# A change to a kernel

A Trainium2 kernel in Tile for eight cores. Each change is traced through the code before it is run; then its result is given, and at the end why.

## The inputs

From the reference program:

~~~python
D_MODEL = 1024
BATCH = 1
SEQ = 1024
DEPTH = 2
N_META = 16
EXPAND = 2
D_INNER = EXPAND * D_MODEL
BLOCK = 128
ROPE_THETA = 10000.0
EPS = 1e-6
NEG_INF = -1e30
MLA_HEADS = 8
MLA_Q_RANK = 384
MLA_KV_RANK = 256
MLA_NOPE = 128
MLA_ROPE = 64
MLA_QK = MLA_NOPE + MLA_ROPE
MLA_V = 128
MLA_WIDTH = MLA_HEADS * MLA_V
SWA_HEADS = 8
SWA_KV_HEADS = 2
SWA_REP = SWA_HEADS // SWA_KV_HEADS
SWA_HEAD_DIM = 128
SWA_WINDOW = 128
SWA_WIDTH = SWA_HEADS * SWA_HEAD_DIM
SWA_KV_WIDTH = SWA_KV_HEADS * SWA_HEAD_DIM
LRU_WIDTH = D_INNER
LRU_BLOCKS = 16
LRU_BLOCK_DIM = LRU_WIDTH // LRU_BLOCKS
LRU_C = 8.0
CONV_WIDTH = 4
CONV_PAD_LEFT = 2
CONV_PAD_RIGHT = 1
EVEN_SPLITS = (MLA_Q_RANK, MLA_KV_RANK, MLA_ROPE, SWA_WIDTH, SWA_KV_WIDTH, SWA_KV_WIDTH, D_INNER)
EVEN_IN = MLA_Q_RANK + MLA_KV_RANK + MLA_ROPE + SWA_WIDTH + 2 * SWA_KV_WIDTH + D_INNER
ODD_SPLITS = (LRU_WIDTH, D_INNER)
ODD_IN = LRU_WIDTH + D_INNER
N_EVEN = (DEPTH + 1) // 2
N_ODD = DEPTH // 2
~~~

The reference program's inputs, by name, type and shape, before any split over the cores:

~~~text
x: bfloat16 [1, 1024, 1024]
meta_tokens: bfloat16 [16, 1024]
norm_g: bfloat16 [2, 1024]
even_w_in: bfloat16 [1, 1024, 4288]
mla_g_q_lat: bfloat16 [1, 384]
mla_g_kv_lat: bfloat16 [1, 256]
mla_w_uq: bfloat16 [1, 384, 8, 192]
mla_w_ukv: bfloat16 [1, 256, 8, 256]
mla_g_qn: bfloat16 [1, 192]
mla_g_kn: bfloat16 [1, 192]
swa_g_qn: bfloat16 [1, 128]
swa_g_kn: bfloat16 [1, 128]
swa_sink: bfloat16 [1, 8]
even_w_out: bfloat16 [1, 2048, 1024]
odd_w_in: bfloat16 [1, 1024, 4096]
lru_conv_w: bfloat16 [1, 4, 2048]
lru_conv_b: bfloat16 [1, 2048]
lru_w_a: bfloat16 [1, 2, 16, 128, 128]
lru_b_a: bfloat16 [1, 2, 2048]
lru_w_x: bfloat16 [1, 2, 16, 128, 128]
lru_b_x: bfloat16 [1, 2, 2048]
lru_lambda: bfloat16 [1, 2, 2048]
odd_w_out: bfloat16 [1, 2048, 1024]
~~~

## The kernel

This version passes the check below. Parts that the changes do not touch are left out, as marked.

~~~python
import numpy as np
import concourse.bass as bass
from concourse import mybir
from concourse.replica_groups import PhysicalAddress, get_dma_mask_from_physical, logical_to_physical_core_id
BF = mybir.dt.bfloat16
FP = mybir.dt.float32
HF = mybir.dt.float16
ACT = mybir.ActivationFunctionType
ALU = mybir.AluOpType
AX = mybir.AxisListType
W8 = ("core_a", "core_b", "hbm")
GROUPS = [list(range(8))]
T = 1040
EPS = 1e-6
def input_shard_spec():
    return {
        "x": (None, W8, None),
        "mla_w_uq": (None, None, W8, None),
        "mla_w_ukv": (None, None, W8, None),
        "swa_sink": (None, W8),
        "lru_conv_w": (None, None, W8),
        "lru_conv_b": (None, W8),
# ... lines 23 to 30 left out
    def cs(dim):
        inv = (10000.0 ** (-np.arange(0, dim, 2, dtype=np.float32) / dim)).astype(np.float32)
        ang = pos[:, None] * inv[None, :]
        return np.cos(ang).astype(np.float32).T, np.sin(ang).astype(np.float32).T
# ... lines 35 to 69 left out
def kernel(tc, ins, outs):
    nc = tc.nc
    import contextlib
    te, ve, se, gp, sy = nc.tensor, nc.vector, nc.scalar, nc.gpsimd, nc.sync
# ... lines 74 to 79 left out
    def after(dma, ins_):
        tc.add_manual_dep(
            dma.ins, ins_.ins.name,
            mybir.DependencyInfo(mybir.DependencyClass.Sync, mybir.DependencyReason.DATA), reason="pace")
    LNEXP = "natural_log_exp_and_others"
    with contextlib.ExitStack() as es:
        cst = es.enter_context(tc.sbuf_pool(name="cst", bufs=1))
        esp = contextlib.ExitStack()
        psS = esp.enter_context(tc.tile_pool(name="psS", bufs=1, space=bass.MemoryType.PSUM))
        esa = contextlib.ExitStack()
        psA = esa.enter_context(tc.tile_pool(name="psA", bufs=1, space=bass.MemoryType.PSUM))
        def ph(shape=(128, 512), dt=FP, name="h"):
            return psA.tile(list(shape), dt, name=name, tag="h", bufs=6)
        def psw(shape, dt=FP, name="sw"):
            return psS.tile(shape, dt, name=name, tag="sw", bufs=1)
        def psm(shape, dt=FP, name="sm"):
            return psS.tile(shape, dt, name=name, tag="sm", bufs=1)
        es0 = contextlib.ExitStack()
        p0 = es0.enter_context(tc.sbuf_pool(name="p0", bufs=1))
        E = mybir.EngineType
        esm = contextlib.ExitStack()
        esm.enter_context(tc.manual_schedule(engines={E.PE, E.Activation, E.DVE}))
        R_, M_ = slice(0, 1024), slice(1024, 1040)
# ... lines 103 to 105 left out
        xt = cst.tile([128, 1024], BF, name="xt")
        xm = p0.tile([16, 1024], BF, name="xm", tag="th", bufs=2)
        xm2 = cst.tile([2, 1024], BF, name="xm2")
        con = cst.tile([128, con_np.shape[1]], BF, name="con")
        rowsg = cst.tile([16, 128], BF, name="rowsg")
        rows0 = cst.tile([32, 128], BF, name="rows0")
        rows1 = cst.tile([64, 128], BF, name="rows1")
        g0b = p0.tile([128, 1024], BF, name="g0b", tag="qraw")
        wrm = p0.tile([128, 512], BF, name="wrm", tag="warm")
        ve.memset(wrm[:], 0.0)
        ve.memset(rows0[:], 0.0)
        epsc = cst.tile([128, 1], FP, name="epsc")
        ve.memset(epsc[:], EPS)
        epsc2 = cst.tile([1, 1], FP, name="epsc2")
        gp.memset(rows1[:], 0.0)
        sy.dma_start(out=xt[:], in_=ins["x"][0])
        se.dma_start(out=xm[:], in_=ins["meta_tokens"][:, :])
        sy.dma_start(out=con[:, 0:576], in_=con_d[:, 0:576])
        se.dma_start(out=g0b[:], in_=ins["norm_g"][0:1, :].to_broadcast([128, 1024]))
        conh0 = con[:, 0:320].bitcast(HF)
        identh, onesh, perm64 = conh0[:, 0:128], conh0[:, 128:256], conh0[:, 256:320]
        identb, onesb = con[:, 320:448], con[:, 448:576]
# ... lines 128 to 131 left out
        GQL, GKL, GKR, SGK, SGQ = 0, 3, 5, 6, 7
        GQN, GQR, GKN = 0, 1, 2
        CW, CB, BA, BX, LAM = 4, 12, 14, 18, 22
        def row0(r, src, n=1, w=128):
            se.dma_start(out=rows0[r:r + n, 0:w], in_=src)
        def row1(r, src, n=1, lo=0, hi=128):
            sy.dma_start(out=rows1[r:r + n, lo:hi], in_=src)
        w_sp = p0.tile([128, 8, 1216], BF, name="w_sp", tag="A")
# ... lines 140 to 143 left out
        w_q = p0.tile([128, 8, 128], BF, name="w_q")
# ... lines 145 to 150 left out
        town = p0.tile([128, 4, 144], HF, name="town")
        sy.dma_start(out=town[:], in_=own_d[bass.ds(pid, 1)].rearrange("o p a f -> (o p) a f"))
        wps = ph(name="wps")
        def warm(n):
            for _ in range(n):
                te.matmul(wps[:], wrm[:, 0:128], wrm[:], start=True, stop=True)
        warm(14)
        def rstd(out, in_, d, tmp):
            p = in_.shape[0]
            se.activation(tmp, in_, ACT.Ln, bias=epsc[0:p, :], scale=1.0 / d)
            se.activation(out, tmp, ACT.Exp, scale=-0.5)
        zst = p0.tile([128, 1], FP, name="zst")
        zr = p0.tile([128, 1], FP, name="zr")
        zl = p0.tile([128, 1], FP, name="zl")
        mst = p0.tile([16, 1], FP, name="mst")
        mrs = p0.tile([16, 1], FP, name="mrs")
        mls = p0.tile([16, 1], FP, name="mls")
        junk = p0.tile([128, 1024], BF, name="junk", tag="mpt", bufs=3)
        junk2 = p0.tile([16, 1024], BF, name="junk2", tag="th", bufs=2)
# ... lines 170 to 174 left out
        zt = p0.tile([128, 1024], HF, name="zt", tag="mpt", bufs=3)
        zsend = p0.tile([128, 8, 128], HF, name="zsend")
        zc = p0.tile([128, 8, 144], HF, name="zc")
# ... lines 178 to 190 left out
        zall = p0.tile([128, 8, 8, 128], HF, name="zall")
        pace = p0.tile([1, 8], FP, name="pace")
        paced = []
        def nosync(a, b):
            tc.add_manual_dep(a.ins, b.ins.name,
                              mybir.DependencyInfo(mybir.DependencyClass.NoSync, mybir.DependencyReason.DATA),
                              reason="issue order")
        def gate_dma(trig):
            n = len(paced)
            m = gp.memset(pace[:, n:n + 1], 0.0)
            nosync(m, trig)
            paced.append(m)
            return m
        def coll(o, i, stream, **kw):
            with tc.collective(replica_groups=GROUPS, shared_outs=[o], sems=1, stream=stream) as cc:
                inc = cc.remote_dma_broadcast_einops(o, i, remote_sem=cc.sems[0], **kw)
                cc.wait_inc(cc.sems[0], inc, acquire=[o])
                return cc.last_trigger
        coll(zall[:], zsend[:], "s0", repeat="R p k f -> S p R k f")
        zm = p0.tile([16, 1024], HF, name="zm", tag="th", bufs=2)
# ... lines 211 to 215 left out
        def ld(o, i, a=None):
            d_ = sy.dma_start(out=o, in_=i)
            after(d_, zcopy if a is None else a)
        wuq = p0.tile([128, 3, 192], BF, name="wuq")
        ld(wuq[:], ins["mla_w_uq"][0, :, 0, :].rearrange("(k p) e -> p k e", p=128))
        wukv = p0.tile([128, 2, 256], BF, name="wukv")
        ld(wukv[:], ins["mla_w_ukv"][0, :, 0, :].rearrange("(k p) e -> p k e", p=128))
        ld(con[:, 576:], con_d[:, 576:])
        w_g = p0.tile([128, 8, 2, 128], BF, name="w_g", tag="wg")
# ... lines 225 to 237 left out
        sink = p0.tile([128, 1], BF, name="sink")
        sy.dma_start(out=sink[:], in_=ins["swa_sink"][0:1, 0:1].to_broadcast([128, 1]))
        SCQ, SKV, SKP, NA = 0, 384, 640, 768
        SKS, SVS, NB = 0, 256, 512
        sndA = p0.tile([128, NA], HF, name="sndA")
        sndB = p0.tile([128, NB], HF, name="sndB")
        met = p0.tile([128, 8, 16], HF, name="met")
        kp2 = p0.tile([128, 2, 144], HF, name="kp2")
        cols0 = cst.tile([128, 32], FP, name="cols0")
# ... lines 247 to 250 left out
        for col, nb in ((0, 3), (384, 2)):
            lp = ph([128, nb, 144], name="lp")
            lps.append(lp)
            for b in range(nb):
                for k in range(8):
                    te.matmul(lp[:, b], w_sp[:, k, col + b * 128:col + b * 128 + 128], zc[:, k],
                              start=k == 0, stop=k == 7)
            sq = p0.tile([128, nb, 144], BF, name="sq%d" % nb)
# ... lines 259 to 261 left out
        for k in range(8):
            te.matmul(pp[:], w_sp[:, k, 640:704], zc[:, k], start=k == 0, stop=k == 7)
        lst = [ph((128, 144), name="lst")[:] for _ in range(2)]
        rs = p0.tile([128, 2, 144], FP, name="lrs")
        rl = p0.tile([128, 2, 144], FP, name="lrl")
        def lat_stats(i, nb, dim):
            for b in range(nb):
                te.matmul(lst[i], onesb, lps[2 * i + 1][:, b], start=b == 0, stop=b == nb - 1)
            rstd(rs[:, i], lst[i], dim, rl[:, i])
        def lat_out(i, nb, off, mb):
            lp = lps[2 * i]
            r3 = rs[:, i:i + 1]
            ve.tensor_tensor(sndA[:, off:off + nb * 128].rearrange("p (b f) -> p b f", b=nb), lp[:, :, 0:128],
                             r3[:, :, 0:128].to_broadcast([128, nb, 128]), ALU.mult)
            return ve.tensor_tensor(met[:, mb:mb + nb], lp[:, :, 128:144],
                                    r3[:, :, 128:144].to_broadcast([128, nb, 16]), ALU.mult)
        lat_stats(0, 3, 384.0)
        psq = p0.tile([64, 144], BF, name="psq")
        se.activation(psq[:], pp[:], ACT.Square)
        lat_stats(1, 2, 256.0)
        pab = p0.tile([64, 2, 144], HF, name="pab")
        for q in range(2):
            ve.scalar_tensor_tensor(pab[:, q], pp[:], cols0[0:64, GKR:GKR + 1], town[0:64, 2 + q], ALU.mult, ALU.mult)
        pst = psw([128, 2, 144], name="pst")
        te.matmul(pst[:, 0], onesb[0:64, :], psq[:], start=True, stop=True)
        te.matmul(pst[0:64, 1], identh[0:64, 0:64], pab[:, 0], start=True, stop=False)
        te.matmul(pst[0:64, 1], perm64[0:64, :], pab[:, 1], start=False, stop=True)
        lat_out(0, 3, SCQ, 0)
# ... lines 290 to 296 left out
        latA = p0.tile([128, 8, NA], HF, name="latA")
        acopy = gate_dma(coll(latA[:], sndA[:], "s1", repeat="R p f -> S p R f"))
        ld(w_sp[:, :, 704:1216], win[:, :, 1728:2240], acopy)
        tab = p0.tile([128, 3, T], HF, name="tab", tag="C")
        ld(tab[:], tab_d[:, :, :], acopy)
        wuf = p0.tile([128, 3, 256], HF, name="wuf")
        wkf = p0.tile([128, 2, 256], HF, name="wkf")
# ... lines 304 to 311 left out
        gs = p0.tile([128, 2, T], HF, name="gs")
        CS = (slice(0, 512), slice(512, 1024))
        def gate(m, c, alloc, act=False):
            gb = alloc((128, 512), name="gb")
            for k in range(8):
                te.matmul(gb[:], w_g[:, k, m], zall[:, 4 * c:4 * c + 4, k, :], start=k == 0, stop=k == 7)
            (se.copy if act else ve.tensor_copy)(gs[:, m, CS[c]], gb[:])
        def gate_meta():
            gm = ph([128, 2, 16], name="gm")
            for m in range(2):
                for k in range(8):
                    te.matmul(gm[:, m], w_g[:, k, m], zc[:, k, 128:144], start=k == 0, stop=k == 7)
            ve.tensor_copy(gs[:, :, M_], gm[:])
        def silu(m):
            th = p0.tile([128, T], HF, name="thg", tag="th", bufs=2)
            se.activation(th[:], gs[:, m], ACT.Tanh, scale=0.5)
            ve.tensor_scalar(th[:], th[:], 1.0, 0.5, ALU.add, ALU.mult)
            ve.tensor_tensor(gs[:, m], th[:], gs[:, m], ALU.mult)
        sqq = p0.tile([128, T], BF, name="sqq", tag="th", bufs=2)
        qraw = p0.tile([128, T], HF, name="qraw", tag="qraw")
        qm = psm([128, 16], name="qm")
        for c in range(2):
            qb = ph(name="qb")
            for k in range(8):
                te.matmul(qb[:], w_q[:, k], zall[:, 4 * c:4 * c + 4, k, :], start=k == 0, stop=k == 7)
            se.activation(sqq[:, CS[c]], qb[:], ACT.Square)
            ve.tensor_scalar(qraw[:, CS[c]], qb[:], cols0[:, SGQ:SGQ + 1], None, ALU.mult)
        for k in range(8):
            te.matmul(qm[:], w_q[:, k], zc[:, k, 128:144], start=k == 0, stop=k == 7)
        se.activation(sqq[:, M_], qm[:], ACT.Square)
        ve.tensor_scalar(qraw[:, M_], qm[:], cols0[:, SGQ:SGQ + 1], None, ALU.mult)
        gate(1, 0, ph)
        gate(1, 1, ph, True)
        gate_meta()
        mq = ph([128, 3, 16], name="mq")
        def uqm(i, co):
            for k in range(3):
                te.matmul(mq[:, i], wuf[:, k, co:co + 128], met[:, k], start=k == 0, stop=k == 2)
        uqm(0, 0)
        uqm(1, 128)
        sq8 = p0.tile([128, 2, 16], BF, name="sq8")
        se.activation(sq8[:, 0], mq[:, 0], ACT.Square)
        se.activation(sq8[0:64, 1], mq[0:64, 1], ACT.Square)
        te.matmul(mq[:, 2], onesb, sq8[:, 0], start=True, stop=False)
        te.matmul(mq[:, 2], onesb[0:64, :], sq8[0:64, 1], start=False, stop=True)
        rs8 = p0.tile([128, 16], FP, name="rs8")
        rl8 = p0.tile([128, 16], FP, name="rl8")
        rstd(rs8[:], mq[:, 2], 192.0, rl8[:])
        ve.tensor_scalar(rs8[:], rs8[:], 192.0 ** -0.5, None, ALU.mult)
        def qstats(out, sqs, tiles=(8, 0, 1, 2, 3, 4, 5, 6, 7, 9)):
            for t in tiles:
                n, c, lo = (128, 8, 0) if t == 8 else (16, 8, 1024) if t == 9 else (128, t, t * 128)
                for i, (s_, pr) in enumerate(sqs):
                    te.matmul(out[0:n, c:c + 1], s_[0:pr, lo:lo + n], onesb[0:pr, 0:1],
                              start=i == 0, stop=i == len(sqs) - 1)
        def qscale(nsc, sc, ss, d):
            tmp = p0.tile(list(ss.shape), FP, name="qsl", tag="qsl", bufs=2)
            rstd(sc[:], ss[:], float(d), tmp[:])
            ve.tensor_scalar(nsc[:], sc[:], -float(d) ** -0.5, None, ALU.mult)
            ve.tensor_scalar(sc[:], sc[:], float(d) ** -0.5, None, ALU.mult)
        ssq = psw([128, 9], name="ssq")
        qstats(ssq, [(sqq, 128)])
        scq = p0.tile([128, 9], FP, name="scq")
        nscq = p0.tile([128, 9], FP, name="nscq")
        qscale(nscq, scq, ssq, 128)
        cols = cst.tile([128, 64], FP, name="cols")
        rps1 = psw([128, 64], BF, name="rps1")
        te.transpose(rps1[:], rows1[:], identb[0:64, 0:64])
        ve.tensor_copy(cols[:], rps1[:])
        mm_ = psm([128, 5, 16], name="mm_")
        ksq = p0.tile([128, T], BF, name="ksq", tag="sqt", bufs=2)
        rkb = p0.tile([128, T], FP, name="rkb", tag="D")
        k1T = p0.tile([128, T], HF, name="k1T")
        k2T = p0.tile([128, T], HF, name="k2T")
        q1T = p0.tile([128, T], HF, name="q1T")
        q2T = p0.tile([128, T], HF, name="q2T")
        sq1 = p0.tile([128, T], BF, name="sq1", tag="sqt", bufs=2)
        sq2 = p0.tile([128, T], BF, name="sq2", tag="th", bufs=2)
        tmg = p0.tile([128, T], HF, name="tmg")
        t_i = gp.tensor_scalar(tmg[:], tab[:, 2], cols[:, GQR:GQR + 1], 1.0, ALU.mult, ALU.mult)
        qab = p0.tile([128, 2, T], HF, name="qab")
        for q in range(2):
# ... lines 394 to 396 left out
        for c in range(2):
            kk = ph(name="k1p")
            k1p.append(kk)
            for k in range(2):
# ... lines 401 to 407 left out
        def uq(co, c):
            pb = ph(name="uq")
            for k in range(3):
                te.matmul(pb[:], wuf[:, k, co:co + 128],
                          latA[:, 4 * c:4 * c + 4, k * 128:k * 128 + 128], start=k == 0, stop=k == 2)
            return pb
        def q1(c):
            p_ = uq(0, c)
            ve.tensor_scalar(q1T[:, CS[c]], p_[:], cols[:, GQN:GQN + 1], None, ALU.mult)
            return p_
        def q2(c):
            p_ = uq(128, c)
            ve.tensor_tensor(q2T[:, CS[c]], p_[:], tmg[:, CS[c]], ALU.mult)
            se.activation(sq2[0:64, CS[c]], p_[0:64], ACT.Square)
        q10 = q1(0)
        for c in range(2):
            rk_ = ph(name="rkp")
            te.matmul(rk_[:], onesb, ksq[:, CS[c]], start=True, stop=False)
            te.matmul(rk_[:], selh, latA[:, 4 * c:4 * c + 4, SKP:SKP + 128], start=False, stop=True)
            se.activation(rkb[:, CS[c]], rk_[:], ACT.Ln, bias=epsc[:], scale=1.0 / 192)
        te.matmul(mm_[:, 4], onesb, ksq[:, M_], start=True, stop=False)
        te.matmul(mm_[:, 4], selh, met[:, 5], start=False, stop=True)
        se.activation(rkb[:, M_], mm_[:, 4], ACT.Ln, bias=epsc[:], scale=1.0 / 192)
        se.activation(sq1[:, CS[0]], q10[:], ACT.Square)
        spl = cst.tile([128, 4], FP, name="spl")
        ab = cst.tile([128, 4], FP, name="ab")
        bh = cst.tile([128, 8], FP, name="bh")
        ve.tensor_scalar(spl[:], cols[:, LAM:LAM + 4], -1.0, None, ALU.mult)
        ve.tensor_tensor(ab[:], spl[:], cols[:, LAM:LAM + 4], ALU.max)
        ve.scalar_tensor_tensor(q1T[:, M_], mq[:, 0], cols[:, GQN:GQN + 1], rs8[:], ALU.mult, ALU.mult)
        q8b = p0.tile([128, 16], FP, name="q8b")
        ve.tensor_tensor(q8b[:], mq[:, 1], rs8[:], ALU.mult)
        se.activation(ab[:], ab[:], ACT.Exp, scale=-1.0)
        se.activation(ab[:], ab[:], ACT.Ln, bias=1.0)
        kp = psw([128, 2, 144], name="kp")
        for b in range(2):
            for k in range(8):
                te.matmul(kp[:, b], w_sp[:, k, 704 + b * 128:704 + b * 128 + 128], zc[:, k],
                          start=k == 0, stop=k == 7)
        for c in range(2):
            se.activation(rkb[:, CS[c]], rkb[:, CS[c]], ACT.Exp, scale=-0.5)
        se.activation(rkb[:, M_], rkb[:, M_], ACT.Exp, scale=-0.5)
        sqk = p0.tile([128, 2, 144], BF, name="sqk")
        se.activation(sqk[:], kp[:], ACT.Square)
        q11 = q1(1)
        kst = ph([128, 2, 144], name="kst")
        te.matmul(kst[:], onesb, sqk[:], start=True, stop=True)
        for c in range(2):
            k2 = ph(name="k2p")
            k2p.append(k2)
            te.matmul(k2[:], duph, latA[:, 4 * c:4 * c + 4, SKP:SKP + 128], start=True, stop=True)
        krs = p0.tile([128, 2, 144], FP, name="krs")
        krl = p0.tile([128, 2, 144], FP, name="krl")
        rstd(krs[:], kst[:], 128.0, krl[:])
        se.activation(sq1[:, CS[1]], q11[:], ACT.Square)
        for c in range(2):
            ve.scalar_tensor_tensor(k1T[:, CS[c]], k1p[c][:], cols[:, GKN:GKN + 1], rkb[:, CS[c]], ALU.mult, ALU.mult)
        ve.scalar_tensor_tensor(k1T[:, M_], mm_[:, 2], cols[:, GKN:GKN + 1], rkb[:, M_], ALU.mult, ALU.mult)
        ve.tensor_tensor(k2T[:, M_], mm_[:, 3], rkb[:, M_], ALU.mult)
        np1 = ph([128, 256], name="np1")
        for k in range(8):
            te.matmul(np1[:], zc[:, k, 0:128], w_sp[:, k, 960:1216], start=k == 0, stop=k == 7)
        kn_ = p0.tile([128, 2, 144], HF, name="kn_")
        ve.scalar_tensor_tensor(kn_[:], kp[:], cols0[:, SGK:SGK + 1], krs[:], ALU.mult, ALU.mult)
        kab = p0.tile([128, 2, 2, 144], HF, name="kab")
# ... lines 473 to 476 left out
        q2(0)
        kro = psw([128, 2, 144], name="kro")
        te.matmul(kro[:], identh, kab[:, 0], start=True, stop=False)
        te.matmul(kro[:], permh, kab[:, 1], start=False, stop=True)
        ve.tensor_copy(sndB[:, SKS:SKS + 256].rearrange("p (b f) -> p b f", b=2), kro[:, :, 0:128])
        latB = p0.tile([128, 8, NB], HF, name="latB")
# ... lines 483 to 486 left out
        vv = p0.tile([128, 9, 128], HF, name="vv")
        for t0 in (0, 4, 8):
            nt = 4 if t0 < 8 else 1
            n = 128 if t0 < 8 else 16
            vp = ph([128, 4, 128], name="vp")
            for t in range(t0, t0 + nt):
                for k in range(2):
# ... lines 494 to 496 left out
        ve.tensor_copy(met[:, 6:8], kro[:, :, 128:144])
        ssm = ph([128, 8], name="ssm")
        qstats(ssm, [(sq1, 128), (sq2, 64)], range(8))
        scm = p0.tile([128, 8], FP, name="scm")
        nscm = p0.tile([128, 8], FP, name="nscm")
        qscale(nscm, scm, ssm, 192)
        w0 = cst.tile([128, 16, 1024], BF, name="w0")
# ... lines 504 to 506 left out
        w1r = cst.tile([128, 8, 4, 128], BF, name="w1r")
# ... lines 508 to 510 left out
        wlr = cst.tile([128, 2, 2, 2, 128], BF, name="wlr")
# ... lines 512 to 514 left out
        w1f = w1r.bitcast(HF) if hasattr(w1r, "bitcast") else w1r[:].bitcast(HF)
        ld(xm2[:], ins["meta_tokens"][bass.ds(pid * 2, 2), :], kcopy)
        se.preload_act_table(ACT.Tanh)
        ksT = p0.tile([128, T], HF, name="ksT")
        vsw = p0.tile([128, 8, 128], HF, name="vsw")
        vsmw = p0.tile([16, 128], HF, name="vsmw")
        def kv_swa():
            ve.tensor_copy(ksT[:, R_].rearrange("p (r f) -> p r f", r=8), latB[:, :, bass.ds(g4 * 128 + SKS, 128)])
            ve.tensor_copy(ksT[:, M_], met[:, bass.ds(g4 + 6, 1), :].rearrange("p a f -> p (a f)"))
            ve.tensor_copy(vsw[:], latB[:, :, bass.ds(g4 * 128 + SVS, 128)])
            ve.tensor_copy(vsmw[:], vsm[:, bass.ds(g4 * 128, 128)])
        nsink = p0.tile([128, 1], FP, name="nsink")
        ve.tensor_scalar(nsink[:], sink[:], -1.0, None, ALU.mult)
        ys = [cst.tile([128, 8, 130], BF, name="ys%d" % m) for m in range(2)]
        snm = p0.tile([128, 9], FP, name="snm")
        sl_ = p0.tile([128, 9], FP, name="sl_")
        gp.memset(snm[:], 0.0)
        gp.memset(sl_[:], 0.5)
        smr = p0.tile([128, 9], FP, name="smr")
        ssk = p0.tile([128, 9], FP, name="ssk")
        slv = p0.tile([128, 9], FP, name="slv")
        onec = p0.tile([128, 1], FP, name="onec")
        gp.memset(onec[:], -1.0)
        sinkf = p0.tile([128, 1], FP, name="sinkf")
        ve.tensor_copy(sinkf[:], sink[:])
        st = {}
        def kbs_of(t):
            if t == 8:
                return [(0, 0)], 0, 144, 128
            if 0 < t < 7:
                return [(0, t - 1), (128, t + 1), (256, t)], 0, 400, 384
            return [(128, 1 if t == 0 else 6), (256, t)], 128, 400, 384
        def swa_s(t):
            n = 128 if t < 8 else 16
            tc0 = t * 128
            qt = qsT[:, tc0:tc0 + n]
            sc = psw([128, 400], name="sc")
            st["sc", t] = sc
            if t == 8:
                te.matmul(sc[0:n, 0:128], qt, ksT[:, 0:128], start=True, stop=False)
                te.matmul(sc[0:n, 0:128], identb[0:16, 0:16], masks[0:16, 256:384], start=False, stop=True)
                te.matmul(sc[0:n, 128:144], qt, ksT[:, M_], start=True, stop=True)
            else:
                if 0 < t < 7:
                    te.matmul(sc[:, 0:256], qt,
                              ksT[:, R_].rearrange("p (b f) -> p b f", f=128)[:, t - 1:t + 2:2, :],
                              start=True, stop=False)
                    te.matmul(sc[:, 0:256], identb, masks[:, 0:256], start=False, stop=True)
                else:
                    kb = 1 if t == 0 else 6
                    mo = 128 if t == 0 else 0
                    te.matmul(sc[:, 128:256], qt, ksT[:, kb * 128:kb * 128 + 128], start=True, stop=False)
                    te.matmul(sc[:, 128:256], identb, masks[:, mo:mo + 128], start=False, stop=True)
                te.matmul(sc[:, 256:384], qt, ksT[:, tc0:tc0 + 128], start=True, stop=True)
                te.matmul(sc[:, 384:400], qt, ksT[:, M_], start=True, stop=True)
        def swa_max(t):
            n = 128 if t < 8 else 16
            _, lo, hi, _ = kbs_of(t)
            ve.tensor_reduce(smr[0:n, t:t + 1], st["sc", t][0:n, lo:hi], AX.X, ALU.max)
            ve.tensor_scalar(snm[0:n, t:t + 1], smr[0:n, t:t + 1], nscq[0:n, t:t + 1], nsink[0:n, :], ALU.mult, ALU.min)
        def swa_exp(t):
            n = 128 if t < 8 else 16
            _, lo, hi, _ = kbs_of(t)
            pt = p0.tile([128, 400], HF, name="spt", tag="spt", bufs=2)
            st["pt", t] = pt
            se.activation(pt[0:n, lo:hi], st["sc", t][0:n, lo:hi], ACT.Exp, bias=snm[0:n, t:t + 1],
                          scale=scq[0:n, t:t + 1], accum_out=sl_[0:n, t:t + 1])
            se.activation(ssk[0:n, t:t + 1], snm[0:n, t:t + 1], ACT.Exp, bias=sinkf[0:n, :])
        def swa_norm(t):
            n = 128 if t < 8 else 16
            _, lo, hi, _ = kbs_of(t)
            c_ = slice(t, t + 1)
            pt = st["pt", t]
            eng = gp if t < 7 else ve
            eng.tensor_tensor(slv[0:n, c_], sl_[0:n, c_], ssk[0:n, c_], ALU.add)
            if t < 7:
                gp.tensor_tensor(slv[0:n, c_], slv[0:n, c_], onec[0:n, :], ALU.pow)
            else:
                ve.reciprocal(slv[0:n, c_], slv[0:n, c_])
            eng.tensor_scalar(pt[0:n, lo:hi], pt[0:n, lo:hi], slv[0:n, c_], 1.0, ALU.mult, ALU.mult)
        def swa_tr(t):
# ... lines 596 to 601 left out
            for i, (co, kb) in enumerate(kbs):
                te.transpose(ptp[:, i, 0:n], pt[0:n, co:co + 128], identh[0:n, 0:n])
            te.transpose(ptp[0:16, 3, 0:n], pt[0:n, mcol:mcol + 16], identh[0:n, 0:n])
            pts = p0.tile([128, 4, 128], HF, name="pts", tag="pts", bufs=2)
            st["pts", t] = pts
            se.copy(pts[:, 0:nk, 0:n], ptp[:, 0:nk, 0:n])
            se.copy(pts[0:16, 3, 0:n], ptp[0:16, 3, 0:n])
        def swa_pv(t):
# ... lines 610 to 616 left out
            if t < 8:
                ve.tensor_tensor(ys[1][:, t, 0:128], op_[:, 0:128], gs[:, 1, t * 128:t * 128 + 128], ALU.mult)
            else:
                ve.tensor_tensor(ys[1][:, :, 128:130], op_[:, 0:16].rearrange("p (s f) -> p s f", s=8),
                                 gs[:, 1, M_].rearrange("p (s f) -> p s f", s=8), ALU.mult)
        sms = p0.tile([128, 8, 16], FP, name="sms")
        mxm = p0.tile([128, 8], FP, name="mxm")
        mxr = p0.tile([128, 8], FP, name="mxr")
        nmx = p0.tile([128, 8], FP, name="nmx")
        lsum = p0.tile([128, 3, 8], FP, name="lsum")
        pT = p0.tile([128, 9, T], HF, name="pT", tag="A")
        gp.memset(nmx[:], 0.0)
        gp.memset(lsum[:], 0.5)
        def mla_meta():
            smm = pmid([128, 8, 16], name="smm")
            for t in range(8):
                te.matmul(smm[:, t], q1T[:, t * 128:t * 128 + 128], k1T[:, M_], start=True, stop=False)
                te.matmul(smm[:, t], q2T[:, t * 128:t * 128 + 128], k2T[:, M_], start=False, stop=True)
            ve.tensor_reduce(mxm[:], smm[:], AX.X, ALU.max)
            ve.tensor_tensor(sms[:], smm[:], scm[:].unsqueeze(2).to_broadcast([128, 8, 16]), ALU.mult)
        m8 = {}
        def m8_s():
            t8 = m8["t"] = psm([128, 512], name="t8")
            s8 = m8["s"] = t8[:, 0:144].rearrange("p (b f) -> p b f", b=9)
            for kb in range(9):
                ks_, n = (slice(kb * 128, kb * 128 + 128), 128) if kb < 8 else (M_, 16)
                te.matmul(s8[0:n, kb], k1T[:, ks_], q1T[:, M_], start=kb == 0, stop=False, skip_group_check=True)
                te.matmul(s8[0:n, kb], k2T[:, ks_], q2T[:, M_], start=False, stop=False, skip_group_check=True)
        def m8_max():
            r8 = p0.tile([128, 16], BF, name="r8")
            ve.tensor_reduce(r8[:], m8["s"][:, 0:8].rearrange("p b f -> p f b"), AX.X, ALU.max)
            ve.tensor_tensor(r8[0:16], r8[0:16], m8["s"][0:16, 8], ALU.max)
            rt = psw([16, 128], BF, name="rt")
            te.transpose(rt[0:16, :], r8[:], identb)
            x8 = p0.tile([16, 1], FP, name="x8")
            ve.tensor_reduce(x8[:], rt[0:16, :], AX.X, ALU.max)
            d8 = p0.tile([16, 16], BF, name="d8")
            ve.tensor_scalar(d8[:], identb[0:16, 0:16], x8[:], -1.0, ALU.mult, ALU.mult)
            te.matmul(m8["s"][:, 0:8], onesb[0:16, :], d8[:].unsqueeze(1).to_broadcast([16, 8, 16]),
                      start=False, stop=True, skip_group_check=True)
            te.matmul(m8["s"][0:16, 8], onesb[0:16, 0:16], d8[:], start=False, stop=True, skip_group_check=True)
        def m8_exp():
            se.activation(pT[:, 0:8, M_], m8["s"][:, 0:8], ACT.Exp)
            se.activation(pT[0:16, 8, M_], m8["s"][0:16, 8], ACT.Exp)
        def m8_pv():
            o8 = m8["t"][:, 256:288].rearrange("p (b f) -> p b f", b=2)
            for kb in range(9):
                n = 128 if kb < 8 else 16
                te.matmul(o8[:, 0], vv[0:n, kb], pT[0:n, kb, M_], start=kb == 0, stop=kb == 8, skip_group_check=True)
            for kb in range(9):
                n = 128 if kb < 8 else 16
                te.matmul(o8[:, 1], onesb[0:n, :], pT[0:n, kb, M_], start=kb == 0, stop=kb == 8, skip_group_check=True)
            l8 = p0.tile([128, 16], FP, name="l8")
            ve.reciprocal(l8[:], o8[:, 1])
            y8 = m8["y"] = p0.tile([128, 16], FP, name="y8")
            ve.tensor_tensor(y8[:], o8[:, 0], l8[:], ALU.mult)
        def m8_y():
            ve.tensor_tensor(ys[0][:, :, 128:130], m8["y"][:].rearrange("p (s f) -> p s f", s=8),
                             gs[:, 0, M_].rearrange("p (s f) -> p s f", s=8), ALU.mult)
        def mla_s(t):
            n = 128 if t < 8 else 16
            ts_ = slice(t * 128, t * 128 + n)
            sb_ = pbig("ms")
            st["sb", t] = sb_
            for c in range(2):
                te.matmul(sb_[0:n, CS[c]], q1T[:, ts_], k1T[:, CS[c]], start=True, stop=False)
            for c in range(2):
                te.matmul(sb_[0:n, CS[c]], q2T[:, ts_], k2T[:, CS[c]], start=False, stop=True)
        def mla_max(t):
            n = 128 if t < 8 else 16
            ve.tensor_reduce(mxr[0:n, t:t + 1], st["sb", t][0:n], AX.X, ALU.max)
            ve.scalar_tensor_tensor(nmx[0:n, t:t + 1], mxr[0:n, t:t + 1], mxm[0:n, t:t + 1], nscm[0:n, t:t + 1],
                                    ALU.max, ALU.mult)
        def mla_exp(t):
            n = 128 if t < 8 else 16
            pt = p0.tile([128, T], HF, name="mpt", tag="mpt", bufs=3)
            st["mpt", t] = pt
            se.activation(pt[0:n, R_], st["sb", t][0:n], ACT.Exp, bias=nmx[0:n, t:t + 1], scale=scm[0:n, t:t + 1],
                          accum_out=lsum[0:n, 0, t:t + 1])
            se.activation(pt[0:n, M_], sms[0:n, t], ACT.Exp, bias=nmx[0:n, t:t + 1], accum_out=lsum[0:n, 1, t:t + 1])
        def mla_tr(t):
            n = 128 if t < 8 else 16
            ts_ = slice(t * 128, t * 128 + n)
            tp = pmid([128, 8, 128], HF, name="mtp")
            for kb in range(8):
                te.transpose(tp[:, kb, 0:n], st["mpt", t][0:n, kb * 128:kb * 128 + 128], identh[0:n, 0:n])
            ve.tensor_copy(pT[:, 0:8, ts_], tp[:, :, 0:n])
        def mla_norm(t, eng):
            n = 128 if t < 8 else 16
            c_ = slice(t, t + 1)
            pt = st["mpt", t]
            eng.tensor_tensor(lsum[0:n, 2, c_], lsum[0:n, 0, c_], lsum[0:n, 1, c_], ALU.add)
            if eng is ve:
                ve.reciprocal(lsum[0:n, 2, c_], lsum[0:n, 2, c_])
            else:
                gp.tensor_tensor(lsum[0:n, 2, c_], lsum[0:n, 2, c_], onec[0:n, :], ALU.pow)
            eng.tensor_scalar(pt[0:n], pt[0:n], lsum[0:n, 2, c_], 1.0, ALU.mult, ALU.mult)
        def grp_b(t0):
            cs_ = slice(t0 * 128, t0 * 128 + 256)
            tpm = pmid([16, 4, 128], HF, name="tpm")
            for t in range(t0, t0 + 2):
                te.transpose(tpm[:, t - t0], st["mpt", t][:, M_], identh)
            ve.tensor_copy(pT[0:16, 8, cs_].rearrange("p (a f) -> p a f", a=2), tpm[:, 0:2])
        def grp_c(t0):
            cs_ = slice(t0 * 128, t0 * 128 + 256)
            op_ = pmid([128, 256], name="opm")
            for kb in range(8):
                te.matmul(op_[:], vv[:, kb], pT[:, kb, cs_], start=kb == 0, stop=False)
            te.matmul(op_[:], vv[0:16, 8], pT[0:16, 8, cs_], start=False, stop=True)
            ve.tensor_tensor(ys[0][:, t0:t0 + 2, 0:128], op_[:].rearrange("p (s f) -> p s f", s=2),
                             gs[:, 0, cs_].rearrange("p (s f) -> p s f", s=2), ALU.mult)
        hps = [None] * 3
        HK = ((0, 3), (3, 3), (6, 2))
        def out_res(g):
            k0, nk = HK[g]
            hp = hps[g]
            first = True
            for k in range(k0, k0 + nk):
                ds_ = slice(k * 128, k * 128 + 128)
                te.matmul(hp[:, k - k0, 0:128], xt[:, ds_], identb, start=first, stop=False, skip_group_check=True)
                first = False
                te.matmul(hp[:, k - k0, 128:130], xm2[:, ds_], identb[0:2, 0:2], start=False, stop=False, skip_group_check=True)
        def out_part(g, m):
            k0, nk = HK[g]
            hp = hps[g]
            for k in range(k0, k0 + nk):
                ds_ = slice(k * 128, k * 128 + 128)
                for r in range(8):
                    te.matmul(hp[:, k - k0], w0[:, m * 8 + r, ds_], yr[m][:, r],
                              start=False, stop=m == 1 and r == 7, skip_group_check=True)
        yr = [cst.tile([128, 8, 130], BF, name="yr%d" % m) for m in range(2)]
        esa.close()
        esb = contextlib.ExitStack()
        psB = esb.enter_context(tc.tile_pool(name="psB", bufs=1, space=bass.MemoryType.PSUM))
        def pbig(name):
            return psB.tile([128, 1024], FP, name=name, tag="big", bufs=2)
        def pmid(shape, dt=FP, name="mid"):
            return psB.tile(shape, dt, name=name, tag="mid", bufs=2)
        hpb = []
        def fill(n):
            for _ in range(n):
                te.matmul(hpb[-1][:, 512:1024], w0[:, 0, 0:128], w0[:, 0, 0:512], start=True, stop=True)
        mla_meta()
        mla_s(0)
        m8_s()
        mla_max(0)
        mla_s(1)
        vmT = pmid([128, 2, 16], name="vmT")
        for b in range(2):
            for k in range(8):
                te.matmul(vmT[:, b], w_sp[:, k, 960 + b * 128:1088 + b * 128], zc[:, k, 128:144], start=k == 0, stop=k == 7)
        vmc = p0.tile([128, 2, 16], HF, name="vmc")
        ve.tensor_copy(vmc[:], vmT[:])
        silu(1)
        mla_exp(0)
        m8_max()
        mla_max(1)
        m8_exp()
        qsT = p0.tile([128, T], HF, name="qsT", tag="qraw")
        for c in range(2):
            qrb = pmid([128, 512], name="qrb")
            te.matmul(qrb[:], identh, qab[:, 0, CS[c]], start=True, stop=False)
            te.matmul(qrb[:], permh, qab[:, 1, CS[c]], start=False, stop=True)
            se.copy(qsT[:, CS[c]], qrb[:])
        qrm = pmid([128, 16], name="qrm")
        te.matmul(qrm[:], identh, qab[:, 0, M_], start=True, stop=False)
        te.matmul(qrm[:], permh, qab[:, 1, M_], start=False, stop=True)
        se.copy(qsT[:, M_], qrm[:])
        vm2 = pmid([16, 2, 128], HF, name="vm2")
        for b in range(2):
            te.transpose(vm2[:, b], vmc[:, b], identh)
        vsm = p0.tile([16, 256], HF, name="vsm")
        ve.tensor_copy(vsm[:].rearrange("p (b f) -> p b f", b=2), vm2[:])
        colsg = cst.tile([128, 16], FP, name="colsg")
        rpsg = psw([128, 16], BF, name="rpsg")
        te.transpose(rpsg[:], rowsg[:], identb[0:16, 0:16])
        ve.tensor_copy(colsg[:], rpsg[:])
        mla_norm(0, ve)
        kv_swa()
        m8_pv()
        ve.scalar_tensor_tensor(spl[:], spl[:], 0.0, ab[:], ALU.max, ALU.add)
        ve.tensor_scalar(spl[:], spl[:], -4.0, None, ALU.mult)
        ve.tensor_scalar(bh[:], cols[:, BA:BA + 8], 0.5, None, ALU.mult)
        cdg = cst.tile([128, 8, 128], HF, name="cdg")
        for i in range(8):
            gp.tensor_scalar(cdg[:, i], identh, cols[:, CW + i:CW + i + 1], 1.0, ALU.mult, ALU.mult)
        for i in range(10):
            a, b = i, i - 1
            if a < 9:
                swa_s(a)
                swa_max(a)
            if i < 7:
                mla_exp(i + 1)
            if i == 2:
                silu(0)
                m8_y()
            if i < 6:
                mla_s(i + 2)
                mla_max(i + 2)
            if i < 7:
                mla_norm(i + 1, gp if i < 6 else ve)
            if a < 9:
                swa_exp(a)
# ... lines 820 to 828 left out
                hps[i - 7] = hpb[i - 7][:, 0:390].rearrange("p (k f) -> p k f", k=3)
                out_res(i - 7)
            if i >= 7:
                fill(2)
            if i < 2:
                gate(0, i, pmid)
            if i in (1, 3, 5, 7):
                grp_b(i - 1)
            elif i in (2, 4, 6, 8):
                grp_c(i - 2)
            if i == 8:
                coll(yr[0][:], ys[0][:], "s1", rearrange="R p S f -> S p R f")
            if b >= 0:
# ... lines 842 to 844 left out
        for k in range(8):
            f_i = gp.tensor_scalar(w1f[:, k], w1r[:, k], colsg[:, G1 + k:G1 + k + 1], 1.0, ALU.mult, ALU.mult)
            nosync(f_i, fold_after)
        hps[2] = pmid([128, 3, 130], name="hp2")
        out_res(2)
        for g in range(3):
# ... lines 851 to 854 left out
        hT = p1.tile([128, 8, 130], FP, name="hT")
        hsq = p1.tile([128, 8, 130], BF, name="hsq")
# ... lines 857 to 861 left out
        for k in range(8):
            te.matmul(hss[:], onesb, hsq[:, k], start=k == 0, stop=k == 7)
        fill(22)
        hrs = p1.tile([128, 130], FP, name="hrs")
        hrl = p1.tile([128, 130], FP, name="hrl")
        rstd(hrs[:], hss[:], 1024.0, hrl[:])
        z1s = [p1.tile([128, 4, 130], HF, name="z1s%d" % h) for h in range(2)]
        z1 = [p1.tile([128, 8, 4, 130], HF, name="z1_%d" % h, tag="z1_%d" % h) for h in range(2)]
        for h in range(2):
            ve.tensor_tensor(z1s[h][:], hT[:, 4 * h:4 * h + 4], hrs[:].unsqueeze(1).to_broadcast([128, 4, 130]), ALU.mult)
            trig_z1 = coll(z1[h][:], z1s[h][:], "s%d" % (2 + h), repeat="R p k f -> S p R k f")
        se.preload_act_table(ACT.Tanh)
        hhi = p1.tile([128, 8, 128], BF, name="hhi")
        hlo = p1.tile([128, 8, 128], BF, name="hlo")
# ... lines 876 to 880 left out
        w2 = p1.tile([128, 16, 1024], BF, name="w2")
# ... lines 882 to 886 left out
        psC = es.enter_context(tc.tile_pool(name="psC", bufs=1, space=bass.MemoryType.PSUM))
        def b3(name, slot):
            return psC.tile([128, 1536], FP, name=name, tag="b3" + slot, bufs=1)
        def m1(name, shape=(128, 512)):
            return psC.tile(list(shape), FP, name=name, tag="m1", bufs=2)
        CH = ((0, 512), (512, 1024))
        us = [p1.tile([128, T + 3], HF, name="u%d" % j) for j in range(2)]
        xcs = [p1.tile([128, T], HF, name="xc%d" % j) for j in range(2)]
# ... lines 895 to 901 left out
        def u_mm(o, b, h, c):
            for k in range(4):
                zz = z1[h][:, 4 * c:4 * c + 4, k, 0:128] if c < 2 else z1[h][:, :, k, 128:130]
                te.matmul(o, w1f[:, 4 * h + k, b], zz, start=h == 0 and k == 0, stop=h == 1 and k == 3)
        def u_metas():
            for j in range(2):
                for h in range(2):
                    u_mm(um[:, 16 * j:16 * j + 16], j, h, 2)
            for j in range(2):
                se.copy(us[j][:, 2:18], um[:, 16 * j:16 * j + 16])
        def u0_out(c):
            se.copy(us[0][:, 18 + 512 * c:530 + 512 * c], u0s[c])
        def u1_out():
            ve.tensor_copy(us[1][:, 18:1042], up1[:, 0:1024])
        def conv(j, mid=None):
            for c0, c1 in CH + ((1024, 1040),):
                o = m1("cb", (128, c1 - c0))
                for tp_ in range(4):
                    te.matmul(o[:], cdg[:, tp_ * 2 + j], us[j][:, c0 + tp_:c1 + tp_], start=tp_ == 0, stop=tp_ == 3)
                ve.tensor_scalar(xcs[j][:, c0:c1], o[:], cols[:, CB + j:CB + j + 1], None, ALU.add)
                if mid and c0 == 512:
                    mid()
        rbs, ths, as_, hds = {}, {}, {}, {}
        def ri(j, d, q, slot):
            rb = b3("rb", slot)
            for c0, c1 in CH + ((1024, 1040),):
                te.matmul(rb[:, c0:c1], wlr[:, q, d, j], xcs[j][:, c0:c1], start=True, stop=True)
            rbs[j, d, q] = rb
        def ri_th(j, d, q):
            rb = rbs[j, d, q]
            th = p1.tile([128, T], HF, name="thl", tag="thl%d" % q, bufs=2)
            bc = bh[:, q * 4 + d * 2 + j:q * 4 + d * 2 + j + 1]
            se.activation(th[:], rb[:, 0:T], ACT.Tanh, bias=bc, scale=0.5)
            ths[j, d, q] = th
        def a_exp(j, d):
            sc_ = spl[:, d * 2 + j:d * 2 + j + 1]
            a = p1.tile([128, T], FP, name="a", tag="a", bufs=3)
            se.activation(a[:], ths[j, d, 0][:], ACT.Exp, bias=sc_, scale=sc_)
            as_[j, d] = [a]
        t1_i = []
        def t1_(j, d):
            th = ths[j, d, 1]
            t1 = p1.tile([128, T], HF, name="t1", tag="t1", bufs=3)
            gp.tensor_scalar(th[:], th[:], 1.0, 1.0, ALU.add, ALU.mult)
            t1_i.append(gp.tensor_tensor(t1[:], th[:], xcs[j][:], ALU.mult))
            as_[j, d, "t"] = t1
        def a_sq(j, d):
            a = as_[j, d][0]
            ve.tensor_scalar(a[:], a[:], 1.0, None, ALU.min)
            a2 = p1.tile([128, T], FP, name="a2", tag="a2", bufs=3)
            ve.tensor_tensor(a2[:], a[:], a[:], ALU.mult)
            as_[j, d].append(a2)
        def sqrt_(j, d):
            s = p1.tile([128, T], HF, name="s", tag="s", bufs=3)
            se.activation(s[:], as_[j, d][1][:], ACT.Sqrt, bias=0.0625, scale=-0.0625)
            as_[j, d].append(s)
        def scan(j, d):
            a, _, s = as_[j, d]
            bb = p1.tile([128, T], HF, name="bb", tag="bb", bufs=2)
            ve.tensor_tensor(bb[:], as_[j, d, "t"][:], s[:], ALU.mult)
            h_ = p1.tile([128, T], HF, name="h_", tag="h%d" % d, bufs=2)
            if d == 0:
                ve.tensor_tensor_scan(h_[:], a[:], bb[:], 0.0, ALU.mult, ALU.add)
            else:
                ve.tensor_tensor_scan(h_[:, ::-1], a[:, ::-1], bb[:, ::-1], 0.0, ALU.mult, ALU.add)
            hds[j, d] = h_
        ggs = [p1.tile([128, 1024], HF, name="gg%d" % j) for j in range(2)]
        gps, gth = {}, {}
        def g1_mm(j, c):
            pb = gps[j, c] = m1("g1")
            for h in range(2):
                u_mm(pb[:], 2 + j, h, c)
        def g1_th(j, c):
            th = gth[j, c] = p1.tile([128, 512], HF, name="thg", tag="thg", bufs=2)
            se.activation(th[:], gps[j, c][:], ACT.Tanh, scale=0.5)
        def g1_out(j, c):
            ve.scalar_tensor_tensor(ggs[j][:, 512 * c:512 * c + 512], gth[j, c][:], 1.0, gps[j, c][:], ALU.add, ALU.mult)
        y1s = [p1.tile([128, 8, 128], BF, name="y1s%d" % j) for j in range(2)]
        y1r = [p1.tile([128, 8, 128], BF, name="y1r%d" % j) for j in range(2)]
        def ysend(j):
            hs = p1.tile([128, 1024], HF, name="hs", tag="hs", bufs=1)
            ve.tensor_tensor(hs[:], hds[j, 0][:, 16:], hds[j, 1][:, 16:], ALU.add)
            ve.tensor_tensor(y1s[j][:], hs[:].rearrange("p (s f) -> p s f", s=8),
                             ggs[j][:].rearrange("p (s f) -> p s f", s=8), ALU.mult)
            coll(y1r[j][:], y1s[j][:], "s%d" % j, rearrange="R p S f -> S p R f")
# ... lines 987 to 1053 left out
        def fpart(q, j):
            for r in range(8):
                te.matmul(fps[q][:, 0:256], y1r[j][:, r], w2[:, 2 * r + j, q * 256:q * 256 + 256], start=False,
                          stop=j == 1 and r == 7, skip_group_check=True)
# ... lines 1058 to 1062 left out
        fin = p1.tile([128, 4, 256], BF, name="fin")
        fall = [p1.tile([128, 8, 256], BF, name="fall%d" % q, tag=("z1_0", "z1_1", "a2", "a2")[q],
# ... lines 1065 to 1092 left out
~~~

## The check

Each version is built for the chip and then run in the instruction-level simulator with its race detector on. The run must end, and the outputs must be finite and agree with the reference within bounds. A version can fail by a data race, a semaphore race, a deadlock, NaN or inf, wrong values, a read of memory that it has not written, or a refusal by the build. The simulator fills memory that was never written with NaN and refuses most reads of bytes that still belong to an earlier tile. Tile gives a tile its slot at its first write; tiles of one tag take their slots in the order in which the code first writes them, while other ready work may be reordered; a deadlock over slots is found when the kernel is built.

## Change 1, to the kernel above

~~~diff
--- before.py
+++ after.py
@@ -322,9 +322,12 @@
                 for k in range(8):
                     te.matmul(gm[:, m], w_g[:, k, m], zc[:, k, 128:144], start=k == 0, stop=k == 7)
             ve.tensor_copy(gs[:, :, M_], gm[:])
+        sth = {}
+        def silu_th(m):
+            th = sth[m] = p0.tile([128, T], HF, name="thg", tag="th", bufs=2)
+            se.activation(th[:], gs[:, m], ACT.Tanh, scale=0.5)
         def silu(m):
-            th = p0.tile([128, T], HF, name="thg", tag="th", bufs=2)
-            se.activation(th[:], gs[:, m], ACT.Tanh, scale=0.5)
+            th = sth[m]
             ve.tensor_scalar(th[:], th[:], 1.0, 0.5, ALU.add, ALU.mult)
             ve.tensor_tensor(gs[:, m], th[:], gs[:, m], ALU.mult)
         sqq = p0.tile([128, T], BF, name="sqq", tag="th", bufs=2)
@@ -341,8 +344,6 @@
         se.activation(sqq[:, M_], qm[:], ACT.Square)
         ve.tensor_scalar(qraw[:, M_], qm[:], cols0[:, SGQ:SGQ + 1], None, ALU.mult)
         gate(1, 0, ph)
-        gate(1, 1, ph, True)
-        gate_meta()
         mq = ph([128, 3, 16], name="mq")
         def uqm(i, co):
             for k in range(3):
@@ -352,12 +353,6 @@
         sq8 = p0.tile([128, 2, 16], BF, name="sq8")
         se.activation(sq8[:, 0], mq[:, 0], ACT.Square)
         se.activation(sq8[0:64, 1], mq[0:64, 1], ACT.Square)
-        te.matmul(mq[:, 2], onesb, sq8[:, 0], start=True, stop=False)
-        te.matmul(mq[:, 2], onesb[0:64, :], sq8[0:64, 1], start=False, stop=True)
-        rs8 = p0.tile([128, 16], FP, name="rs8")
-        rl8 = p0.tile([128, 16], FP, name="rl8")
-        rstd(rs8[:], mq[:, 2], 192.0, rl8[:])
-        ve.tensor_scalar(rs8[:], rs8[:], 192.0 ** -0.5, None, ALU.mult)
         def qstats(out, sqs, tiles=(8, 0, 1, 2, 3, 4, 5, 6, 7, 9)):
             for t in tiles:
                 n, c, lo = (128, 8, 0) if t == 8 else (16, 8, 1024) if t == 9 else (128, t, t * 128)
@@ -374,6 +369,14 @@
         scq = p0.tile([128, 9], FP, name="scq")
         nscq = p0.tile([128, 9], FP, name="nscq")
         qscale(nscq, scq, ssq, 128)
+        gate(1, 1, ph, True)
+        te.matmul(mq[:, 2], onesb, sq8[:, 0], start=True, stop=False)
+        te.matmul(mq[:, 2], onesb[0:64, :], sq8[0:64, 1], start=False, stop=True)
+        rs8 = p0.tile([128, 16], FP, name="rs8")
+        rl8 = p0.tile([128, 16], FP, name="rl8")
+        rstd(rs8[:], mq[:, 2], 192.0, rl8[:])
+        ve.tensor_scalar(rs8[:], rs8[:], 192.0 ** -0.5, None, ALU.mult)
+        gate_meta()
         cols = cst.tile([128, 64], FP, name="cols")
         rps1 = psw([128, 64], BF, name="rps1")
         te.transpose(rps1[:], rows1[:], identb[0:64, 0:64])
@@ -518,9 +521,10 @@
         ksT = p0.tile([128, T], HF, name="ksT")
         vsw = p0.tile([128, 8, 128], HF, name="vsw")
         vsmw = p0.tile([16, 128], HF, name="vsmw")
-        def kv_swa():
+        def k_swa():
             ve.tensor_copy(ksT[:, R_].rearrange("p (r f) -> p r f", r=8), latB[:, :, bass.ds(g4 * 128 + SKS, 128)])
             ve.tensor_copy(ksT[:, M_], met[:, bass.ds(g4 + 6, 1), :].rearrange("p a f -> p (a f)"))
+        def v_swa():
             ve.tensor_copy(vsw[:], latB[:, :, bass.ds(g4 * 128 + SVS, 128)])
             ve.tensor_copy(vsmw[:], vsm[:, bass.ds(g4 * 128, 128)])
         nsink = p0.tile([128, 1], FP, name="nsink")
@@ -646,6 +650,9 @@
             r8 = p0.tile([128, 16], BF, name="r8")
             ve.tensor_reduce(r8[:], m8["s"][:, 0:8].rearrange("p b f -> p f b"), AX.X, ALU.max)
             ve.tensor_tensor(r8[0:16], r8[0:16], m8["s"][0:16, 8], ALU.max)
+            m8["r"] = r8
+        def m8_sub():
+            r8 = m8["r"]
             rt = psw([16, 128], BF, name="rt")
             te.transpose(rt[0:16, :], r8[:], identb)
             x8 = p0.tile([16, 1], FP, name="x8")
@@ -756,47 +763,35 @@
         def fill(n):
             for _ in range(n):
                 te.matmul(hpb[-1][:, 512:1024], w0[:, 0, 0:128], w0[:, 0, 0:512], start=True, stop=True)
+        silu_th(1)
         mla_meta()
         mla_s(0)
-        m8_s()
-        mla_max(0)
-        mla_s(1)
-        vmT = pmid([128, 2, 16], name="vmT")
-        for b in range(2):
-            for k in range(8):
-                te.matmul(vmT[:, b], w_sp[:, k, 960 + b * 128:1088 + b * 128], zc[:, k, 128:144], start=k == 0, stop=k == 7)
-        vmc = p0.tile([128, 2, 16], HF, name="vmc")
-        ve.tensor_copy(vmc[:], vmT[:])
-        silu(1)
-        mla_exp(0)
-        m8_max()
-        mla_max(1)
-        m8_exp()
         qsT = p0.tile([128, T], HF, name="qsT", tag="qraw")
         for c in range(2):
             qrb = pmid([128, 512], name="qrb")
             te.matmul(qrb[:], identh, qab[:, 0, CS[c]], start=True, stop=False)
             te.matmul(qrb[:], permh, qab[:, 1, CS[c]], start=False, stop=True)
             se.copy(qsT[:, CS[c]], qrb[:])
+        mla_s(1)
         qrm = pmid([128, 16], name="qrm")
         te.matmul(qrm[:], identh, qab[:, 0, M_], start=True, stop=False)
         te.matmul(qrm[:], permh, qab[:, 1, M_], start=False, stop=True)
         se.copy(qsT[:, M_], qrm[:])
-        vm2 = pmid([16, 2, 128], HF, name="vm2")
+        mla_max(0)
+        k_swa()
+        mla_exp(0)
+        m8_s()
+        vmT = pmid([128, 2, 16], name="vmT")
         for b in range(2):
-            te.transpose(vm2[:, b], vmc[:, b], identh)
+            for k in range(8):
+                te.matmul(vmT[:, b], w_sp[:, k, 960 + b * 128:1088 + b * 128], zc[:, k, 128:144], start=k == 0, stop=k == 7)
+        mla_max(1)
+        m8_max()
+        vmc = p0.tile([128, 2, 16], HF, name="vmc")
+        ve.tensor_copy(vmc[:], vmT[:])
+        mla_norm(0, ve)
         vsm = p0.tile([16, 256], HF, name="vsm")
-        ve.tensor_copy(vsm[:].rearrange("p (b f) -> p b f", b=2), vm2[:])
         colsg = cst.tile([128, 16], FP, name="colsg")
-        rpsg = psw([128, 16], BF, name="rpsg")
-        te.transpose(rpsg[:], rowsg[:], identb[0:16, 0:16])
-        ve.tensor_copy(colsg[:], rpsg[:])
-        mla_norm(0, ve)
-        kv_swa()
-        m8_pv()
-        ve.scalar_tensor_tensor(spl[:], spl[:], 0.0, ab[:], ALU.max, ALU.add)
-        ve.tensor_scalar(spl[:], spl[:], -4.0, None, ALU.mult)
-        ve.tensor_scalar(bh[:], cols[:, BA:BA + 8], 0.5, None, ALU.mult)
         cdg = cst.tile([128, 8, 128], HF, name="cdg")
         for i in range(8):
             gp.tensor_scalar(cdg[:, i], identh, cols[:, CW + i:CW + i + 1], 1.0, ALU.mult, ALU.mult)
@@ -807,7 +802,11 @@
                 swa_max(a)
             if i < 7:
                 mla_exp(i + 1)
+            if i == 0:
+                m8_sub()
+                m8_exp()
             if i == 2:
+                silu_th(0)
                 silu(0)
                 m8_y()
             if i < 6:
@@ -832,6 +831,20 @@
                 fill(2)
             if i < 2:
                 gate(0, i, pmid)
+            if i == 0:
+                vm2 = pmid([16, 2, 128], HF, name="vm2")
+                for k in range(2):
+                    te.transpose(vm2[:, k], vmc[:, k], identh)
+                ve.tensor_copy(vsm[:].rearrange("p (b f) -> p b f", b=2), vm2[:])
+                v_swa()
+                silu(1)
+                rpsg = pmid([128, 16], BF, name="rpsg")
+                te.transpose(rpsg[:], rowsg[:], identb[0:16, 0:16])
+                ve.tensor_copy(colsg[:], rpsg[:])
+                m8_pv()
+                ve.scalar_tensor_tensor(spl[:], spl[:], 0.0, ab[:], ALU.max, ALU.add)
+                ve.tensor_scalar(spl[:], spl[:], -4.0, None, ALU.mult)
+                ve.tensor_scalar(bh[:], cols[:, BA:BA + 8], 0.5, None, ALU.mult)
             if i in (1, 3, 5, 7):
                 grp_b(i - 1)
             elif i in (2, 4, 6, 8):
~~~

### Trace

1. The hunks in order.
 - `silu` splits into `silu_th` (ACT tanh into a "th" tile kept in `sth`) and `silu` (DVE).
 - `gate(1, 1)`, the `mq[:, 2]` matmuls, `rs8` and `gate_meta` move behind `qscale(nscq, ...)`; this touches PSUM tag "h" (6 slots) and `gs`.
 - `kv_swa` splits into `k_swa` and `v_swa`.
 - `m8_max` is cut: the part from `rt = psw(...)` on becomes `m8_sub`, with `r8` passed in `m8["r"]`.
 - The prelude before the loop is reordered: `silu_th(1)` first, `qsT` earlier, `m8_s` and `vmT` later; `m8_exp`, `vm2`, `rpsg`, `m8_pv` and the `spl`/`bh` lines leave it.
 - At `i == 0` the loop gains `m8_sub(); m8_exp()` between `mla_exp(i + 1)` and `mla_s(i + 2)`.
 - At `i == 2` it gains `silu_th(0)`.
 - After `gate` at `i == 0` come `vm2`, `v_swa`, `silu(1)`, `rpsg` (now tag "mid"), `m8_pv` and the `spl`/`bh` lines.

2. "th" tag, two slots. Order of first writes in the printed lines: `sqq`, `sq2`, th for m=1, th for m=0. Does `silu_th(1)` find a slot? It needs the slot of `sqq`, whose last reader is `qstats(ssq, ...)`, earlier on PE. th for m=0 at i=2 needs the slot of `sq2`, read by `qstats(ssm, ...)` before the loop. `silu(1)` at i=0 reads `sth[1]`, written ahead of `mla_meta`. `gs[:, 1]` is complete by then, because `gate(1, 0)`, `gate(1, 1)` and `gate_meta` all precede it. No cycle here.

3. Tag "h". New order: qb, qb, gb(1,0), `mq`, gb(1,1), gm, k1p, k1p, uq, rkp, rkp. Could `mq`, held until `q8b`, starve the rest? The gb and gm tiles release at their copies. The live set at rkp is `mq`, two k1p, q10 and two rkp, six of six, as many as the old order held. `mq[:, 2]` with `start=True` clears bits in its bank, not data, as the Trainium skill's PSUM page says; `mq[:, 0]` and `mq[:, 1]` are finished and are only read later. `sq8` is written by ACT before these matmuls. Lines 394 to 407 are left out, so some readers of k1p are unseen; nothing printed conflicts.

4. Prelude, tag "mid" (two slots): smm, qrb0, qrb1, qrm, vmT. qrb1 needs smm released: `mxm` and `sms` on DVE are issued in `mla_meta`. qrm needs qrb0, released by its `se.copy`. vmT needs qrb1, likewise. `qsT` takes tag "qraw" after `qraw`, whose visible users lie earlier. Tag "big": ms(0) and ms(1) fill two slots; `mla_s(2)` needs ms(0), read by `mla_max(0)` and `mla_exp(0)`, both in the prelude. This part runs through.

5. `m8_s` takes t8 from tag "sm", after `mm_`, whose printed readers (`k1T[:, M_]`, `k2T[:, M_]`) come earlier. `m8_max` now only fills `r8` on DVE. `pT` has tag "A", shared with `w_sp`; its last printed `w_sp` reader is vmT in the prelude, and `m8_exp` comes later. That too is in order.

6. Trip i=0 by hand. `swa_s(0)` calls `sc = psw([128, 400], name="sc")`, and `psw` is `psS.tile(shape, dt, name=name, tag="sw", bufs=1)`: a single slot. The earlier sw tile, `kro`, is released by its copies, so sc(0) takes the slot. `swa_max(0)` reads it on DVE. `mla_exp(1)` reads ms(1) on ACT; `mla_max(1)` in the prelude has made its bias. Then comes `m8_sub`.

7. `m8_sub` runs `rt = psw([16, 128], BF, name="rt")` and `te.transpose(rt[0:16, :], r8[:], identb)`. This is also tag "sw" with one slot, so the transpose must wait until sc(0) has no accessor left. Who still reads sc(0)? `swa_exp(0)` does: `se.activation(pt[0:n, lo:hi], st["sc", t][0:n, lo:hi], ACT.Exp, ...)`. In the loop it stands under `if a < 9: swa_exp(a)`, after `mla_norm`, hence after `m8_sub` and `m8_exp`.

8. Can `swa_exp(0)` go ahead while the transpose waits? It is an ACT instruction. `esm.enter_context(tc.manual_schedule(engines={E.PE, E.Activation, E.DVE}))` keeps ACT in written order, and the Trainium skill's tensor-engine page describes the ScalarE queue as strict FIFO. On ACT the order is `mla_exp(1)`, `m8_exp`'s two activations, then `swa_exp(0)`.

9. What does `m8_exp` wait for? It reads `m8["s"]`, last written by the two `te.matmul(m8["s"]..., d8 ...)` lines. Those need `d8` (DVE), which needs `x8`, which is `ve.tensor_reduce(x8[:], rt[0:16, :], ...)`, which needs the transpose into `rt`. The cycle is: transpose into rt waits for the release of sc(0); that waits for `swa_exp(0)`; that stands behind `m8_exp` on ACT; that waits for the d8 matmuls; those wait for x8, hence for the transpose. PE order also puts the d8 matmuls behind the stuck transpose.

10. Could anything open it? A second sw slot would, but `bufs=1` is explicit. A release before `swa_exp(0)` would, but a release depends on all accessors. ACT reordering would, but ACT is one of the manually ordered engines; where `esm` closes is not printed, though the code depends on manual order throughout this region. In the old text rt was taken in the prelude, before any sc existed, and x8 freed it; moving it into the loop places it between the write and the last read of sc(0).

11. Remaining places. `vm2` reads `vmc`, written in the prelude; `vsm` is written before `v_swa`. `rpsg` in "mid" follows gate's gb and vm2, whose readers are issued in order. `m8["y"]` is made at i=0 and used at i=2. `colsg` is written at i=0, ahead of the w1f folds after the loop. The values of `spl` and `bh` that trip i=0 leaves are used only after the loop in the printed lines.

12. Weighing: one fault, independent of data and timing: the one-slot tag "sw" is asked for by `rt` while sc(0) still awaits `swa_exp(0)`, which is queued on ACT behind a consumer of `rt`. A deadlock over slots is found when the kernel is built, so it would be met before any value is computed. The forecast is a deadlock.

Verdict before the run: it deadlocks (chance of passing: 3 in 100).

### Result

The version deadlocked.

~~~text
concourse.bass_interp.DeadlockException: Deadlock detected!
Tile rt_834 (needed by I-835, InstMatmult from kernel.py::657) is waiting for a slot of tag 'sw' of pool 'psS' (bufs=1); all of that tag's slots are held by sc_824.
If the tiles on a line above must be live at the same time, raise bufs= for their tag or give some of them another tag.
Core 0, ins I-837, InstTensorReduce from kernel.py::659 deadlocked waiting for instruction I-835, InstMatmult from kernel.py::657 to complete in instruction I-837
Core 0, ins I-839, InstTensorScalarPtr from kernel.py::661 deadlocked waiting for instruction I-837, InstTensorReduce from kernel.py::659 to complete in instruction I-839
Core 0, ins I-840, InstMatmult from kernel.py::662 deadlocked waiting for instruction I-839, InstTensorScalarPtr from kernel.py::661 to complete in instruction I-840
Core 0, ins I-840, InstMatmult from kernel.py::662 deadlocked waiting for instruction I-835, InstMatmult from kernel.py::657 to start in instruction I-840
Core 0, ins I-841, InstMatmult from kernel.py::664 deadlocked waiting for instruction I-839, InstTensorScalarPtr from kernel.py::661 to complete in instruction I-841
Core 0, ins I-841, InstMatmult from kernel.py::664 deadlocked waiting for instruction I-840, InstMatmult from kernel.py::662 to start in instruction I-841
Core 0, ins I-842, InstActivation from kernel.py::666 deadlocked waiting for instruction I-841, InstMatmult from kernel.py::664 to complete in instruction I-842
Core 0, ins I-842, InstActivation from kernel.py::666 deadlocked waiting for instruction I-840, InstMatmult from kernel.py::662 to complete in instruction I-842
Core 0, ins I-843, InstActivation from kernel.py::667 deadlocked waiting for instruction I-841, InstMatmult from kernel.py::664 to complete in instruction I-843
Core 0, ins I-843, InstActivation from kernel.py::667 deadlocked waiting for instruction I-
~~~

## Trying a fix

Steps 7 and 9 found this: rt_834, needed by transpose I-835 (line 657), waits for sc_824's one "sw" slot, while exp I-842 precedes swa_exp(0) and waits through reduce I-837. The message is cut after I-843. Tag "mid" lets m8_sub stay in the loop.

~~~diff
--- before.py
+++ after.py
@@ -654,5 +654,5 @@
         def m8_sub():
             r8 = m8["r"]
-            rt = psw([16, 128], BF, name="rt")
+            rt = pmid([16, 128], BF, name="rt")
             te.transpose(rt[0:16, :], r8[:], identb)
             x8 = p0.tile([16, 1], FP, name="x8")
~~~

rt follows qrm and vmT in the two-slot tag "mid". It takes qrm's slot, freed by the copy into qsT[:, M_], and is released by the x8 reduce, before gate's tile is needed. The bank count stays the same. The remaining risk is the longer life of t8 in the single "sm" slot, now until m8_pv at the end of trip 0; left-out lines likely ask for that tag only from trip 1. Chance of passing: 88 in 100.

The patched version passed the check.

The run confirms that `rt` in tag "mid" removes the deadlock and that the rest of the change passes; it was not run on a chip. The patch cures the fault and keeps `m8_sub` in the loop. It gives up no part of the change, though `rt` now takes a turn in the two "mid" slots. The forecast guessed at left-out lines about tag "sm"; the pass does not show which tiles they take. No other printed line needs mending.

## Why change 1 failed

The rule, from `bufs=1` in `psw` and the message: a second 'sw' tile cannot be written until the first has lost its last accessor, so that accessor may not be queued behind anything that needs the second tile. Before the change `m8_max` held `rt` in the prelude, where it was written, read by the `x8` reduce and freed before any `sc`.

On a chip. The build stops while the instructions are being ordered, so no program exists and nothing reaches a chip.

The trace in hindsight. The forecast was right, by the real cause. Steps 6 to 9 decided it, and the message confirms holder and waiter.

Step 2 is false in "Order of first writes in the printed lines: `sqq`, `sq2`, th for m=1, th for m=0": the printed lines also give tag "th" to `xm`, `junk2` and `zm`, so there are seven tiles. From `sqq` on, the tiles alternate over the two slots here: the m=1 tile still follows `sqq` and the m=0 tile `sq2`, so its conclusion stands. Step 5's list of `mm_`'s printed readers is short by one: the `ACT.Ln` of `mm_[:, 4]` into `rkb` also reads it, and it too is issued earlier, so that conclusion stands as well.

Step 10 rested on a guess about where `esm` closes; step 3 on left-out lines 394 to 396 and 401 to 407 (it is false in calling all of 394 to 407 left out: lines 397 to 400 are printed); step 11 on partly left-out `swa_tr` and `swa_pv`. The patched version's pass settles that the rest of the change passes the check.

To carry over. When a block that takes a tile of a one-slot tag is moved, list the tag's other tiles around its new place, and check that no queue kept in written order puts an accessor of the earlier tile behind something that needs the new tile, directly or through other instructions.
